# A change to a kernel

A Trainium2 kernel in raw Bass. Each change is traced through the code before it is run; then its result is given, and at the end why.

## The inputs

From the reference program:

~~~python
D_MODEL = 2048
BATCH = 1
SEQ = 256
DEPTH = 1
DEC_BATCH = 1
DEC_SEQ = 64
PAST_LEN = 128
CHUNK = 64
Q_BLOCK = 128
D_FF = 5632
SSM_WIDTH = D_MODEL // 2
SSM_GROUP = 16
SSM_GROUPS = SSM_WIDTH // SSM_GROUP
SSM_STATE = 64
MLA_HEADS = 16
QK_NOPE = 128
QK_ROPE = 64
V_DIM = 128
Q_LORA = 768
KV_LORA = 512
ROPE_THETA = 10000.0
MEM_TOKENS = 256
MEM_HEADS = 4
MEM_HEAD_DIM = 128
MEM_WIDTH = MEM_HEADS * MEM_HEAD_DIM
N_BRANCHES = 3
IN_SPLITS = (SSM_WIDTH,
             SSM_WIDTH + Q_LORA,
             SSM_WIDTH + Q_LORA + KV_LORA,
             SSM_WIDTH + Q_LORA + KV_LORA + QK_ROPE,
             SSM_WIDTH + Q_LORA + KV_LORA + QK_ROPE + MEM_WIDTH)
IN_COLS = IN_SPLITS[-1] + N_BRANCHES * D_MODEL
RMS_EPS = 1e-6
NEG_INF = -1e30
MLA_SCALE = (QK_NOPE + QK_ROPE) ** -0.5
MEM_SCALE = MEM_HEAD_DIM ** -0.5
kernel_name = "chunk_causal_s5_mla_memory_hybrid_step"
~~~

The reference program's inputs, by name, type and shape:

~~~text
x_prompt: float32 [1, 256, 2048]
x_sample: float32 [1, 64, 2048]
cache_kv_latent: float32 [1, 1, 128, 512]
cache_k_rope: float32 [1, 1, 128, 64]
cache_mem_k: float32 [1, 1, 256, 4, 128]
cache_mem_v: float32 [1, 1, 256, 4, 128]
state_ssm_re: float32 [1, 1, 64, 64]
state_ssm_im: float32 [1, 1, 64, 64]
mem_prompt: float32 [1, 256, 2048]
ffn1_norm: float32 [1, 2048]
ffn1_w_gate: float32 [1, 2048, 5632]
ffn1_w_up: float32 [1, 2048, 5632]
ffn1_w_down: float32 [1, 5632, 2048]
mix_norm: float32 [1, 2048]
w_in: float32 [1, 2048, 9024]
q_norm: float32 [1, 768]
w_uq: float32 [1, 768, 3072]
kv_norm: float32 [1, 512]
w_uk: float32 [1, 512, 2048]
w_uv: float32 [1, 512, 2048]
ssm_a_re: float32 [1, 64, 64]
ssm_a_im: float32 [1, 64, 64]
ssm_log_dt: float32 [1, 64]
ssm_b_re: float32 [1, 64, 64, 16]
ssm_b_im: float32 [1, 64, 64, 16]
ssm_c_re: float32 [1, 64, 16, 64]
ssm_c_im: float32 [1, 64, 16, 64]
ssm_d: float32 [1, 64, 16]
ssm_w_glu: float32 [1, 1024, 1024]
ssm_b_glu: float32 [1, 1024]
mem_norm: float32 [1, 2048]
w_mem_k: float32 [1, 2048, 512]
w_mem_v: float32 [1, 2048, 512]
w_br_ssm: float32 [1, 1024, 2048]
w_br_mla: float32 [1, 2048, 2048]
w_br_mem: float32 [1, 512, 2048]
w_out: float32 [1, 2048, 2048]
ffn2_norm: float32 [1, 2048]
ffn2_w_gate: float32 [1, 2048, 5632]
ffn2_w_up: float32 [1, 2048, 5632]
ffn2_w_down: float32 [1, 5632, 2048]
final_norm: float32 [2048]
~~~

## The kernel

This version passes the check below. Parts that the changes do not touch are left out, as marked.

~~~python
from contextlib import ExitStack, contextmanager
import numpy as np
import concourse.bass as bass
from concourse import mybir
F32 = mybir.dt.float32
F32R = mybir.dt.float32r
ACT = mybir.ActivationFunctionType
ALU = mybir.AluOpType
AX_X = mybir.AxisListType.X
P = 128
D = 2048
KD = D // P
N_P, N_S = 256, 64
N = N_P + N_S
PAST = 128
KEYS = N_P + PAST + N_S
D_FF = 5632
WIN = 512
FFN_BLOCKS = D_FF // WIN
SSM_W, Q_LORA, KV_LORA, ROPE, MEM_W = 1024, 768, 512, 64, 512
NOPE, HEADS, MEM_HEADS, HD = 128, 16, 4, 128
COL_Q = SSM_W
COL_KV = COL_Q + Q_LORA
COL_KR = COL_KV + KV_LORA
COL_QM = COL_KR + ROPE
COL_GATE = COL_QM + MEM_W
EPS = 1e-6
MLA_SCALE = (NOPE + ROPE) ** -0.5
MEM_SCALE = HD ** -0.5
S_TILES = 32
S_IT = 4
S_STEPS = S_TILES // S_IT
T_BLK = 4
B_P, B_S = N_P // T_BLK, N_S // T_BLK
BLKS = B_P + 1 + B_S
RAW, SPL = 3, 4
G_FFN1, G_MIX, G_FFN2, G_FIN, G_MEM, G_Q, G_KV, G_BGLU, G_D = 0, 16, 32, 48, 64, 80, 86, 90, 98
G_COLS = 98 + S_TILES
C_ID, C_PERM, C_COS, C_SIN, C_HALF, C_MASK = 0, 128, 256, 576, 896, 1024
C_COLS = 1280
# ... lines 41 to 43 left out
FFN_CH = 24 * FFN_BLOCKS
CH_MEM = 0
CH_FFN1 = CH_MEM + 16
CH_Z = CH_FFN1 + FFN_CH
CH_MLA = CH_Z + 56
CH_GLU = CH_MLA + 4 * 12
CH_MERGE = CH_GLU + 8
CH_FFN2 = CH_MERGE + 4 * 48
CH_END = CH_FFN2 + FFN_CH
GR_MEM = (0, 0)
GR_FFN1 = (1, 1)
GR_Z = (1 + 33, 1 + 33)
GR_MLA = (GR_Z[0] + 6, GR_Z[1] + 1)
GR_GLU = (GR_MLA[0] + 16, GR_MLA[1])
GR_MERGE = (GR_GLU[0] + 1, GR_GLU[1] + 1)
GR_FFN2 = (GR_MERGE[0] + 20, GR_MERGE[1] + 20)
GR_END = (GR_FFN2[0] + 33, GR_FFN2[1] + 33)
SQ = {"mem": 0, "ffn1": 8, "mix": 16, "q": 24, "kv": 27, "ffn2": 29, "fin": 37}
AP = {"mem": 0, "ffn1": 8, "mix": 16, "q": 24, "kv": 27, "mix2": 29, "ffn2": 37, "fin": 45}
NORM = {"mem": 0, "ffn1": 1, "mix": 2, "q": 3, "kv": 4, "ffn2": 5, "fin": 6}
MLA_LINKS, MERGE_LINKS = 12, 3
AT_MEM, AT_MLA = 0, MEM_HEADS
MLA_ATT = dict(
# ... lines 67 to 73 left out
MEM_ATT = dict(
# ... lines 75 to 81 left out
def build(nc, t_in, t_out):
    with ExitStack() as ctx:
        def psum(name, shape):
            return ctx.enter_context(nc.psum_tensor(name, shape, F32))
        def sem(name):
            return ctx.enter_context(nc.semaphore(name))
        BASE = 16512
        END = nc.sbuf_usable_end
        class Region:
            def __init__(self, at):
                self.at = at
            def take(self, name, cols, dt=F32):
                shape = [P] + (list(cols) if isinstance(cols, (list, tuple)) else [cols])
                size = 4
                for c in shape[1:]:
                    size *= c
                t = nc.alloc_sbuf_tensor_at(name, shape, dt, offset=self.at)
                self.at += (size + 31) // 32 * 32
                assert self.at <= END, (name, self.at, END)
                return t
        R = Region(BASE)
# ... lines 103 to 120 left out
        M = Region(n0)
# ... lines 122 to 125 left out
        M = Region(n0)
# ... lines 127 to 137 left out
        V = Region(v0)
# ... lines 139 to 142 left out
        B = Region(v16)
# ... lines 144 to 147 left out
        Z = Region(v16)
        cqT = Z.take("cqT", [6, N])
        ckvT = Z.take("ckvT", [4, N])
        krraw = Z.take("krraw", N)
        qmT = Z.take("qmT", [MEM_HEADS, N])
        S = Region(Z.at)
# ... lines 154 to 157 left out
        T = Region(v0 + 61440)
        ymhi = T.take("ymhi", [4, N], F32R)
        ymlo = T.take("ymlo", [4, N], F32R)
        T = Region(v0 + 71680)
# ... lines 162 to 172 left out
        S = Region(v0 + 39680)
# ... lines 174 to 176 left out
        T = Region(v0 + 71680)
        mhi = T.take("mhi", [4, N], F32R)
        mlo = T.take("mlo", [4, N], F32R)
        L = Region(h0)
# ... lines 181 to 202 left out
        U = Region(v0)
# ... lines 204 to 207 left out
        U = Region(v0 + 40960)
# ... lines 209 to 275 left out
        def wait(e, s, base, i=None, per=0):
            e.wait_ge(s, base if i is None else i * per + base)
        def rows(w, r0, n, c0, width):
            return w[bass.ds(r0, n * P), bass.ds(c0, width)].rearrange("(t p) c -> p t c", p=P)
        def load(e, c, src, n, width, i=None, per=0):
            slot = c % RAW
            if c >= RAW:
                wait(e, w_lo, c - RAW + 1, i, per)
            e.dma_start(raw[:, slot, 0:n * width].rearrange("p (t c) -> p t c", t=n), src).then_inc(raw_in[slot], 16)
        def round_w(e, c, size, i=None, per=0):
            slot = c % RAW
            wait(e, raw_in[slot], 16 * (c // RAW + 1), i, 16 * per // RAW)
            if c >= SPL:
                wait(e, w_used, c - SPL + 1, i, per)
            e.activation(whi[:, c % SPL, 0:size], raw[:, slot, 0:size], ACT.Copy).then_inc(w_hi, 1)
        def split_w(e, c, size, i=None, per=0):
            wait(e, w_hi, c + 1, i, per)
            e.tensor_tensor(wlo[:, c % SPL, 0:size], raw[:, c % RAW, 0:size],
                            whi[:, c % SPL, 0:size].bitcast(F32), ALU.subtract).then_inc(w_lo, 1)
        def three(e, out, hi_s, lo_s, hi_m, lo_m, start, stop):
            e.matmul(out, hi_s, hi_m, start=start, stop=False)
            e.matmul(out, hi_s, lo_m, start=False, stop=False)
            return e.matmul(out, lo_s, hi_m, start=False, stop=stop)
        def products(e, c, half, n, width, tiles, ahi, alo, k, first, last, cols=N, i=None, per=0):
            wait(e, w_lo, c + 1, i, per)
            s = c % SPL
            wh = whi[:, s, 0:n * width].rearrange("p (t c) -> p t c", t=n)
            wl = wlo[:, s, 0:n * width].rearrange("p (t c) -> p t c", t=n)
            for q in range(n):
                for m in range(tiles):
                    a, b = wh[:, q, m * P:(m + 1) * P], wl[:, q, m * P:(m + 1) * P]
                    ins = three(e, banks[:, 4 * half + m, 0:cols], a, b, ahi[:, k + q, 0:cols], alo[:, k + q, 0:cols],
                                first and q == 0, last and q == n - 1)
            ins.then_inc(w_used, 1)
        def token_products(e, c, half, n, tiles, ahi, alo, k, first, last, i=None, per=0):
            wait(e, w_lo, c + 1, i, per)
            s = c % SPL
            wh = whi[:, s, :].rearrange("p (t c) -> p t c", t=n)
            wl = wlo[:, s, :].rearrange("p (t c) -> p t c", t=n)
            for q in range(n):
                for m in range(tiles):
                    o = banks[:, 4 * half + m, :]
                    sl = slice(m * P, (m + 1) * P)
                    e.matmul(o, ahi[:, k + q, sl], wh[:, q, :], start=first and q == 0, stop=False)
                    e.matmul(o, alo[:, k + q, sl], wh[:, q, :], start=False, stop=False)
                    ins = e.matmul(o, ahi[:, k + q, sl], wl[:, q, :], start=False, stop=last and q == n - 1)
            ins.then_inc(w_used, 1)
        def ffn_order(first, last):
            g = [("gate", k) for k in range(8)]
            d = [("down", k) for k in range(8)]
            up = [("up", k) for k in range(8)]
            return g + up if first else d if last else g + d + up
        def ffn_stream(e, c0, visit):
            for j, (kind, k) in enumerate(ffn_order(True, False)):
                visit(c0 + j, kind, k, 0, None, 0, "head")
            with e.Fori(0, FFN_BLOCKS - 1) as i:
                for j, (kind, k) in enumerate(ffn_order(False, False)):
                    visit(c0 + 16 + j, kind, k, i, i, 24, "body")
            ce = c0 + 16 + 24 * (FFN_BLOCKS - 1)
            for j, (kind, k) in enumerate(ffn_order(False, True)):
                visit(ce + j, kind, k, FFN_BLOCKS - 1, None, 0, "tail")
        BR = [("ssm", 4, 2, D), ("mla", 8, 2, D + SSM_W), ("mem", 4, 1, D + SSM_W + HEADS * HD)]
        def merge_order(step):
            out, groups = [], [0, 0]
            def window(kind, b, chunks, first, half):
                out.extend((kind, b, first + k, half, groups[half]) for k in range(chunks))
                groups[half] += 1
            for b, (name, nch, n, row) in enumerate(BR):
                if step != "tail":
                    window("gate", b, 8, 0, 0)
                if b == 0 and step != "head":
                    for w in range(4):
                        window("out", 0, 2, 2 * w, 1 - w % 2)
                if step != "tail":
                    window("branch", b, nch, 0, 1)
            return out
        def merge_stream(e, visit, loop=None):
            c, g = CH_MERGE, GR_MERGE
            for j, item in enumerate(merge_order("head")):
                visit(c + j, item, None, "head", g)
            c, g = c + 40, (g[0] + 3, g[1] + 3)
            with (loop or (lambda: e.Fori(0, 3)))() as i:
                for j, item in enumerate(merge_order("body")):
                    visit(c + j, item, i, "body", g)
            c, g = c + 3 * 48, (g[0] + 15, g[1] + 15)
            for j, item in enumerate(merge_order("tail")):
                visit(c + j, item, None, "tail", g)
        Z_WIN = [(0, 512, 0), (512, 512, 1), (COL_Q, 512, 0), (COL_Q + 512, 256, 0), (COL_KV, 512, 0),
                 (COL_KR, 128, 0), (COL_QM, 512, 0)]
        S5_AT = 16 + 2
        def s5_slots(parts):
            at = {}
            for s in range(S_STEPS):
                for part, after in parts:
                    at.setdefault(min(S5_AT + 5 * s + after, 56), []).append((part, s))
            return at
        MLA_ORDER = ([("uq", un, k, n) for un in range(2) for k, n in ((0, 2), (2, 2), (4, 1), (5, 1))]
                     + [("uk", 0, 0, 2), ("uk", 0, 2, 2), ("uv", 0, 0, 2), ("uv", 0, 2, 2)])
        QW = 2 * (NOPE + ROPE)
        def size_of_mla(kind, n):
            return n * (QW if kind == "uq" else WIN)
        with nc.Block() as block:
            @block.sync
            def _(e):
                e.dma_start(s5p[:], t_in["s5p"]).then_inc(s5p_in, 16)
                for q in range(4):
                    e.dma_start(memT[:, 4 * q:4 * q + 4, :],
                                t_in["memT"][512 * q:512 * q + 512].rearrange("(t p) n -> p t n", p=P)).then_inc(mem_in[q], 16)
                e.dma_start(gains[:], t_in["gains"]).then_inc(const_in, 16)
                for k in range(3):
                    load(e, CH_MEM + k, rows(t_in["w_mem_k"], 256 * k, 2, 0, WIN), 2, WIN)
                e.dma_start(const[:], t_in["const"]).then_inc(const_in, 16)
                e.dma_start(x[:], t_in["xT"].rearrange("(t p) n -> p t n", p=P)).then_inc(x_in, 16)
                e.dma_start(mkT[:, :, 256:512], t_in["cmkT"].rearrange("(h p) n -> p h n", p=P)).then_inc(memkv_in, 16)
# ... lines 390 to 394 left out
                    def visit(c, kind, k, b, i, per, step):
                        w = t_in[f"{name}_w_{kind}"]
                        if kind == "down":
                            r0 = b * WIN + (k % 2) * 256
                            c_at = (k // 2) * WIN
                        else:
                            r0 = k * 256
                            c_at = 0 if step == "head" else b * WIN + WIN
                        if step == "body":
                            if kind == "down":
                                r0 = e.snap(r0)
                            else:
                                c_at = e.snap(c_at)
                        load(e, c, rows(w, r0, 2, c_at, WIN), 2, WIN, i, per)
                    ffn_stream(e, c0, visit)
                ffn_loads(CH_FFN1, "ffn1")
                e.wait_ge(half_free[0], 1)
                e.wait_ge(half_free[1], 1)
                e.dma_start(t_out["mkT"].rearrange("(h p) n -> p h n", p=P), mkT[:, :, 0:256]).then_inc(stored, 16)
                e.dma_start(t_out["mv"].rearrange("(t p) n -> p t n", p=P), mv[:, 0:2, :]).then_inc(stored, 16)
                def s5_load(s):
                    if s >= 2:
                        e.wait_ge(own_ready, s - 1)
                    e.dma_start(sw[s % 2][:], t_in["s5w"][:, s]).then_inc(s5_in[s % 2], 16)
                s5_load(0)
                s5_load(1)
                c = CH_Z
                for c_at, width, half in Z_WIN:
                    for k in range(8):
                        n = c - CH_Z
                        if n >= S5_AT + 10 - 3 and (n - S5_AT + 3) % 5 == 0 and (n - S5_AT + 3) // 5 < S_STEPS:
                            s5_load((n - S5_AT + 3) // 5)
                        w, at = (t_in["w_kr2"], 0) if width == 128 else (t_in["w_in"], c_at)
                        load(e, c, rows(w, 256 * k, 2, at, width), 2, width)
                        c += 1
                e.wait_ge(pv_out, MEM_HEADS)
                e.dma_start(past[:], t_in["platT"].rearrange("(t p) n -> p t n", p=P)).then_inc(past_in, 16)
                e.dma_start(kr[0:64, 0, N_P:N_P + PAST], t_in["pkrT"]).then_inc(past_in, 16)
                e.dma_start(kr[64:128, 1, N_P:N_P + PAST], t_in["pkrT"]).then_inc(past_in, 16)
                e.wait_ge(hf_ready, AP["kv"] + 2)
                e.dma_start(t_out["latT"].rearrange("(t p) n -> p t n", p=P), latf[:]).then_inc(lat_out, 16)
                e.wait_ge(kr_rotated, 1)
                e.dma_start(t_out["krT"], krot[0:64, :]).then_inc(lat_out, 16)
                e.wait_ge(ycur_ready, S_STEPS)
                e.dma_start(t_out["states"], states[:]).then_inc(stored, 16)
                with e.Fori(0, 4) as i:
                    for j, (kind, un, k, n) in enumerate(MLA_ORDER):
                        width = QW if kind == "uq" else WIN
                        c_at = e.snap(i * 2 * QW + un * QW) if kind == "uq" else e.snap(i * WIN)
                        load(e, CH_MLA + j, rows(t_in["w_" + kind], k * P, n, c_at, width), n, width, i, 12)
                for w in range(2):
                    for k in range(4):
# ... lines 447 to 471 left out
            def _(e):
                def squares(name, src, pairs, cols=N, groups=None, first_half=0):
                    for p in range(pairs):
                        if name == "mem" and p % 2 == 0:
                            e.wait_ge(mem_in[p // 2], 16)
                        if groups and p % 2 == 0:
                            w = p // 2
                            h = (w + first_half) % 2
                            e.wait_ge(half_free[h], groups[h] - (1 if w < 2 else 0))
                        if p >= 4 or SQ[name]:
                            e.wait_ge(sq_used, SQ[name] + max(p - 3, 0))
                        e.activation(sqs[p % 4][:, :, 0:cols], src[:, 2 * p:2 * p + 2, :], ACT.Square).then_inc(sq_ready, 1)
                def root(name, out, cols=N):
                    e.wait_ge(mean_ready, 2 * NORM[name] + 2)
                    e.activation(out[:, 0:cols], mean[:, 0:cols], ACT.Sqrt).then_inc(rstd_ready, 1)
                def round_h(name, out, pairs, cols=N, first=0, src=hf):
                    for p in range(first, pairs):
                        e.wait_ge(hf_ready, AP[name] + p + 1)
                        e.activation(out[:, 2 * p:2 * p + 2, 0:cols], src[:, p % 2, :, 0:cols], ACT.Copy).then_inc(hf_hi, 1)
                e.wait_ge(s5p_in, 16)
                e.activation(s5v[:, V_DT], s5p[:, S_LDT], ACT.Exp).then_inc(s5_exp, 1)
# ... lines 493 to 513 left out
                def ffn(name, c0, gr):
# ... lines 515 to 520 left out
                    def silu(c_last, i, per, body):
                        wait(e, w_used, c_last + 1, i, per)
                        if body:
                            wait(e, half_free[1], gr[1] + 1, i, 3)
                        for m in range(4):
                            ins = e.activation(silu_g[:, m], banks[:, m, 0:N], ACT.Silu)
                        ins.then_inc(half_free[0], 1)
                    def visit(c, kind, k, b, i, per, step):
                        if c >= c0 + (4 if name == "ffn1" else 3):
                            round_w(e, c, 2 * WIN, i, per)
                        if step == "head" and kind == "up" and k == 2:
                            silu(c - 3, i, per, False)
                        if step == "body" and kind == "down" and k == 2:
                            silu(c - 3, i, per, True)
                    ffn_stream(e, c0, visit)
# ... lines 536 to 540 left out
                round_h("mix", hhi, 8)
                def s5_act(part, s):
                    b = s % 2
                    if part == "pad_b":
                        e.wait_ge(pq_ready, s + 1)
                        if s == 0:
                            e.wait_ge(pads_set, 3)
                        else:
                            e.wait_ge(own_ready, s)
                        for g in range(2):
                            r = slice(64 * g, 64 * g + 64)
                            for k in range(T_BLK):
                                ins = e.activation(bp[r, :, :, k, 16 * g:16 * g + 16], pq[b][r, :, T_BLK - 1 - k, 0],
                                                   ACT.Copy)
                        ins.then_inc(b_padded, 1)
                    elif part == "pad_q":
                        if s >= 1:
                            e.wait_ge(s5_y, s)
                        for g in range(2):
                            r = slice(64 * g, 64 * g + 64)
                            for z in range(2):
                                ins = e.activation(qp[r, z, :, :, 16 * g:16 * g + 16].rearrange("p i j h -> p j i h"),
                                                   pq[b][r, z, :, 1], ACT.Copy)
                        ins.then_inc(q_padded, 1)
                    elif part == "turned":
                        e.wait_ge(s5_turned, s + 1)
                        if s >= 1:
                            e.wait_ge(bu_ready, s)
                        for z in range(2):
                            ins = e.activation(pT[:, z], banks[:, 4 + z, :].rearrange("p (i m) -> p i m", i=S_IT),
                                               ACT.Copy)
                        ins.then_inc(pT_set, 1)
                    elif part == "own":
                        e.wait_ge(own_ready, s + 1)
                        if s >= 1:
                            e.wait_ge(s5_y, s)
                        own = banks[:, 6, 384:512].rearrange("p (i h) -> p i h", i=S_IT)
                        for k in range(T_BLK):
                            for j in range(k, T_BLK):
                                r = 32 * (T_BLK - 1 - (j - k))
                                ins = e.activation(tz[32 * k:32 * k + 32, :, 32 * j:32 * j + 32], own[r:r + 32],
                                                   ACT.Copy)
                        ins.then_inc(tz_set, 1)
                    else:
                        e.wait_ge(ycur_ready, s + 1)
                        e.activation(u4[:, S_IT * s:S_IT * s + S_IT, :], ycur[:],
                                     ACT.Gelu_apprx_tanh).then_inc(gelu_ready, 1)
                s5_at = s5_slots([("gelu", 12), ("pad_b", 2), ("turned", 3), ("own", 4), ("pad_q", 5)])
                def drain(w):
                    e.wait_ge(w_used, CH_Z + 8 * (w + 1))
                    n = Z_WIN[w][1] // P
                    src = banks[:, 0:n, 0:N] if n > 1 else banks[:, 0, 0:N]
                    e.activation(z_out[w - 2], src, ACT.Copy).then_inc(half_free[0], 1)
                z_out = [cqT[:, 0:4], cqT[:, 4:6], ckvT[:], krraw[:], qmT[:]]
                for n in range(56):
                    w = n // 8 - 1
                    if n % 8 == 3 and w >= 2:
                        drain(w)
                    for part, s in s5_at.get(n, []):
                        s5_act(part, s)
                    if n >= 3:
                        round_w(e, CH_Z + n, 2 * Z_WIN[n // 8][1])
                after = dict(gelu=12, pad_b=2, turned=3, own=4, pad_q=5)
                rest = sorted(s5_at[56], key=lambda a: 5 * a[1] + after[a[0]])
                for part, s in rest:
                    if part == "gelu" and s == S_STEPS - 2:
                        drain(6)
                    s5_act(part, s)
                def softmax(att, p_sb, h, i=None):
                    wait(e, max_ready, h + 1, i, 4)
                    for t, (q0, nq, k0, nk, bank, col) in enumerate(att["tiles"]):
                        ins = e.activation(p_sb[0:nq, att["pcols"][t]:att["pcols"][t] + nk],
                                           banks[0:nq, bank, col:col + nk], ACT.Exp, scale=att["scale"],
                                           bias=stats[0:nq, 1, t:t + 1], accum_out=stats[0:nq, 2, t:t + 1])
                    ins.then_inc(exp_ready, 1)
                for h in range(MEM_HEADS):
                    softmax(MEM_ATT, mem_p[h % 2], AT_MEM + h)
                squares("q", cqT, 3)
                root("q", rstd)
                round_h("q", cqhi, 3)
                e.wait_ge(w_used, CH_MLA)
                squares("kv", ckvT, 2)
                root("kv", rstd)
                for p in range(2):
                    e.wait_ge(hf_ready, AP["kv"] + p + 1)
                    for q in range(2):
# ... lines 627 to 643 left out
                def glu_gate(w):
                    e.wait_ge(w_used, CH_GLU + 4 * w + 4)
                    for m in range(4):
                        ins = e.activation(sgl[:, 4 * w + m], banks[:, 4 * w + m, 0:N], ACT.Sigmoid,
                                           bias=gains[:, G_BGLU + 4 * w + m:G_BGLU + 4 * w + m + 1])
                    ins.then_inc(half_free[w], 1)
# ... lines 650 to 655 left out
                def merge_act(c, item, i, step, g):
                    kind, b, k, half, before = item
                    n = BR[b][2] if kind == "branch" else 2
                    if c >= CH_MERGE + 3:
                        round_w(e, c, n * WIN, i, 48)
                    first = kind == "out" if b == 0 and step == "body" else kind == "branch"
                    if step != "tail" and first and k == 2:
                        wait(e, w_used, c - 2, i, 48)
                        if b == 0 and step == "head":
                            e.wait_ge(ys_split, 1)
                        wait(e, half_free[1], g[1] + (before if b else 0), i, 5)
# ... lines 667 to 674 left out
            def _(e):
# ... lines 676 to 678 left out
                e.memset(tz[:], 0.0).then_inc(pads_set, 1)
                def split_h(name, out, hi, pairs, cols=N, first=0, src=hf):
                    for p in range(first, pairs):
                        e.wait_ge(hf_hi, AP[name] + p + 1)
                        e.tensor_tensor(out[:, 2 * p:2 * p + 2, 0:cols], src[:, p % 2, :, 0:cols],
                                        hi[:, 2 * p:2 * p + 2, 0:cols].bitcast(F32), ALU.subtract).then_inc(hf_lo, 1)
                for c in range(3):
                    split_w(e, CH_MEM + c, 2 * WIN)
# ... lines 687 to 691 left out
                def ffn_splits(c0, done):
                    def visit(c, kind, k, b, i, per, step):
                        if c >= c0 + done:
                            split_w(e, c, 2 * WIN, i, per)
                    ffn_stream(e, c0, visit)
# ... lines 697 to 733 left out
            def _(e):
                def sums(name, pairs, cols=N, bank=0):
                    for p in range(pairs):
                        e.wait_ge(sq_ready, SQ[name] + p + 1)
                        for q in range(2):
                            ins = e.matmul(banks[:, bank, 0:cols], ones[:], sqs[p % 4][:, q, 0:cols],
                                           start=p == 0 and q == 0, stop=p == pairs - 1 and q == 1)
                        ins.then_inc(sq_used, 1)
                def window(half, c0, name, ahi, alo, tiles, width, kpairs, group, base=CH_MEM, cols=N, norm=None):
                    for k in range(kpairs):
                        if k == 0 and group:
                            e.wait_ge(half_free[half], group)
                        if norm is not None:
                            e.wait_ge(hf_lo, AP[norm] + k + 1)
                        products(e, c0 + k, half, 2, width, tiles, ahi, alo, 2 * k, k == 0, k == kpairs - 1, cols)
# ... lines 749 to 755 left out
                def ffn(name, c0, gr):
# ... lines 757 to 761 left out
                    def visit(c, kind, k, b, i, per, step):
                        if kind in ("gate", "up"):
                            half = 0 if kind == "gate" else 1
                            if step == "head" and kind == "gate":
                                e.wait_ge(hf_lo, AP[name] + k + 1)
                            if step == "head" and kind == "up" and k == 0:
                                e.wait_ge(half_free[1], gr[1])
                                e.wait_ge(mean_ready, 2 * NORM[name] + 1)
                            if k == 0 and step == "body":
                                wait(e, half_free[half], gr[half] + (1 if kind == "gate" else 3), i, 3)
                            products(e, c, half, 2, WIN, 4, hhi, hlo, 2 * k, k == 0, k == 7, N, i, per)
                        else:
                            w = k // 2
                            half = (1, 0, 1, 0)[w] if step == "body" else (0, 1, 0, 1)[w]
                            if k % 2 == 0:
                                if w == 0:
                                    if step == "body":
                                        wait(e, prod_lo, sbase + 1, i, 1)
                                    else:
                                        e.wait_ge(prod_lo, sbase + FFN_BLOCKS)
                                if step == "body":
                                    wait(e, half_free[half], gr[half] + (1, 2, 2, 3)[w], i, 3)
                                else:
                                    e.wait_ge(half_free[half], gr[half] + 3 * (FFN_BLOCKS - 1) + 1 + w // 2)
                            products(e, c, half, 2, WIN, 4, phi, plo, 2 * (k % 2), k % 2 == 0, k % 2 == 1, N, i, per)
# ... lines 787 to 791 left out
                seen = list(GR_Z)
                def s5_pe(part, s):
                    ident = const[:, C_ID:C_ID + P]
                    if part == "A":
                        e.wait_ge(b_padded, s + 1)
                        if s == 0:
                            e.wait_ge(half_free[1], GR_Z[1] + 1)
                        else:
                            e.wait_ge(pT_set, s)
                        if s >= 2:
                            e.wait_ge(ycur_ready, s - 1)
                        for z in range(2):
                            for i in range(S_IT):
                                ins = e.transpose(banks[:, 4 + z, i * P:(i + 1) * P],
                                                  bp[:, z, i].rearrange("p k h -> p (k h)"), ident)
                        ins.then_inc(s5_turned, 1)
                        if s >= 1:
                            e.wait_ge(bu_read, s)
                            e.wait_ge(tz_set, s)
                        for i in range(S_IT):
                            for z in range(2):
                                ins = e.matmul(banks[:, 6, 384 + 32 * i:384 + 32 * i + 32],
                                               bp[:, z, i].rearrange("p k h -> p (k h)"),
                                               sw[s % 2][:, 4 + 2 * z:6 + 2 * z].rearrange("p a i h -> p (a i h)")
                                               [:, 32 * i:32 * i + 32], start=z == 0, stop=z == 1)
                        ins.then_inc(own_ready, 1)
                    elif part == "B":
                        if s == 0:
                            e.wait_ge(half_free[0], GR_Z[0] + 1)
                        e.wait_ge(pT_set, s + 1)
                        e.wait_ge(tz_set, s + 1)
                        for z in range(2):
                            for i in range(S_IT):
                                ins = e.matmul(banks[:, 6 + z, BLKS * i:BLKS * i + BLKS], pT[:, z, i],
                                               u4[:, S_IT * s + i, :], start=True, stop=True)
                        ins.then_inc(bu_ready, 1)
                    else:
                        e.wait_ge(s5_x, s + 1)
                        e.wait_ge(q_padded, s + 1)
                        if s + 1 < S_STEPS:
                            e.wait_ge(pT_set, s + 2)
                        for i in range(S_IT):
                            o = banks[:, 4, BLKS * i:BLKS * i + BLKS]
                            for z in range(2):
                                e.matmul(o, qp[:, z, i].rearrange("p k h -> p (k h)"), xs[:, z, i, 0:BLKS],
                                         start=z == 0, stop=False)
                            ins = e.matmul(o, tz[:, i], u4[:, S_IT * s + i, :], start=False, stop=True)
                        ins.then_inc(s5_y, 1)
                s5_at = s5_slots([("C", 6), ("A", 0), ("B", 3)])
                for w, (c_at, width, half) in enumerate(Z_WIN):
                    for k in range(8):
                        for part, s in s5_at.get(8 * w + k, []):
                            s5_pe(part, s)
                        if k == 0:
                            e.wait_ge(half_free[half], seen[half])
                            seen[half] += 1
                        if w == 0:
                            e.wait_ge(hf_lo, AP["mix"] + k + 1)
                        products(e, CH_Z + 8 * w + k, half, 2, width, width // P, hhi, hlo, 2 * k, k == 0, k == 7)
                for part, s in sorted(s5_at[56], key=lambda a: 5 * a[1] + dict(A=0, B=3, C=6)[a[0]]):
                    s5_pe(part, s)
                def score(att, h0_, h, keys, queries, extra, i=None):
                    if h0_ + h >= 1:
                        wait(e, exp_ready, h0_ + h, i, 4)
                    for t, (q0, nq, k0, nk, bank, col) in enumerate(att["tiles"]):
                        ops = [(queries[:, h, q0:q0 + nq], keys[:, h, k0:k0 + nk])] + extra(h, t, q0, nq, k0, nk)
                        for n_, (a, b) in enumerate(ops):
                            ins = e.matmul(banks[0:nq, bank, col:col + nk], a, b, start=n_ == 0,
                                           stop=n_ == len(ops) - 1)
                    ins.then_inc(scores, 1)
                def turn(att, h0_, h, p_sb, i=None):
                    wait(e, p_ready, h0_ + h + 1, i, 4)
                    if h0_ + h >= 1:
                        wait(e, pT_ready, h0_ + h, i, 4)
                    for t, kk, nk, bank, col in att["turns"]:
                        nq = att["tiles"][t][1]
                        at = att["pcols"][t] + kk
                        ins = e.transpose(banks[0:nk, bank, col:col + nq], p_sb[h % 2][0:nq, at:at + nk],
                                          const[0:nq, C_ID:C_ID + nq])
                    ins.then_inc(p_turned, 1)
                def weigh(att, h0_, h, values, pT, i=None):
                    wait(e, pT_ready, h0_ + h + 1, i, 4)
                    if h0_ + h >= 1:
                        wait(e, pv_out, h0_ + h, i, 4)
                    for vt, nr, pc, nq, oc, st, sp_ in att["pv"]:
                        ins = e.matmul(banks[:, att["pv_bank"], oc:oc + nq], values[0:nr, vt, h * HD:(h + 1) * HD],
                                       pT[0:nr, pc:pc + nq], start=st, stop=sp_, skip_group_check=True)
                    ins.then_inc(pv_done, 1)
                e.wait_ge(half_free[0], GR_MLA[0])
                e.wait_ge(half_free[1], GR_MLA[1])
                e.wait_ge(ycur_ready, S_STEPS)
                e.wait_ge(memkv_in, 32)
                for h in range(MEM_HEADS + 1):
                    if h < MEM_HEADS:
                        score(MEM_ATT, AT_MEM, h, mkT, qmT, lambda h, t, q0, nq, k0, nk: [])
                    if h >= 1:
                        turn(MEM_ATT, AT_MEM, h - 1, mem_p)
                        weigh(MEM_ATT, AT_MEM, h - 1, mv, mem_pT)
                e.wait_ge(pv_out, MEM_HEADS)
                e.matmul(banks[:, 5, 0:N], const[:, C_PERM:C_PERM + P], krraw[:], start=True, stop=True).then_inc(kr_turned, 1)
                sums("q", 3)
                e.wait_ge(mean_ready, 2 * NORM["q"] + 1)
# ... lines 894 to 899 left out
                def extra(h, t, q0, nq, k0, nk):
                    ops = [(qrope[:, h // 2, q0:q0 + nq], kr[:, h % 2, k0:k0 + nk])]
                    if t < 2:
                        m0 = C_MASK + (128 if t == 0 else 0)
                        ops.append((const[0:1, C_HALF:C_HALF + nq], const[0:1, m0:m0 + nk]))
                    return ops
                def attend(part, h, base, i=None):
                    if part == "S":
                        if h == 0:
                            wait(e, half_free[0], GR_MLA[0] + base - AT_MLA + 4, i, 4)
                            wait(e, q_rotated, (base - AT_MLA) // 2 + 2, i, 2)
                        score(MLA_ATT, base, h, kn, qn, extra, i)
                    elif part == "T":
                        turn(MLA_ATT, base, h, mla_p, i)
                    else:
                        weigh(MLA_ATT, base, h, vv, mla_pT, i)
                def mla_pass(first, i=None):
# ... lines 917 to 919 left out
                    for j, (kind, un, k, n) in enumerate(MLA_ORDER):
                        c = CH_MLA + 12 * n_pass + j
                        for part in beside.get(j, []):
                            attend(part[0], int(part[1]), AT_MLA, i)
                        if j == 10:
# ... lines 925 to 972 left out
            def _(e):
                links = [0, None, 0]
                def link(ins):
                    links[0] += 1
                    ins.then_inc(dve_link, 1)
                    wait(e, dve_link, links[0], links[1], links[2])
                @contextmanager
                def loop(trips, links_a_pass):
                    start = links[0]
                    with e.Fori(0, trips) as i:
                        links[1:] = [i, links_a_pass]
                        yield i
                    assert links[0] - start == links_a_pass, (links[0] - start, links_a_pass)
                    links[0] = start + trips * links_a_pass
                    links[1:] = [None, 0]
                def mean_inv(name, pairs, dim, cols=N, bank=0):
                    e.wait_ge(sq_used, SQ[name] + pairs)
                    e.tensor_scalar(mean[:, 0:cols], banks[:, bank, 0:cols], 1.0 / dim, EPS, ALU.mult,
                                    ALU.add).then_inc(mean_ready, 1)
                    e.wait_ge(mean_ready, 2 * NORM[name] + 1)
                    e.reciprocal(mean[:, 0:cols], mean[:, 0:cols]).then_inc(mean_ready, 1)
                def apply(name, src, rs, g, pairs, cols=N, out=hf):
                    for p in range(pairs):
                        if AP[name] + p >= 2:
                            e.wait_ge(hf_lo, AP[name] + p - 1 if name != "fin" else AP[name])
                        if name == "fin" and p >= 2:
                            e.wait_ge(y_out[p % 2], 16 * (p // 2))
                        for q in range(2):
                            t = 2 * p + q
                            ins = e.scalar_tensor_tensor(out=out[:, p % 2, q, 0:cols], in0=src[:, t, 0:cols],
                                                         scalar=gains[:, g + t:g + t + 1], in1=rs[:, 0:cols],
                                                         op0=ALU.mult, op1=ALU.mult)
                        ins.then_inc(hf_ready, 1)
                def tt(out, a, b, op):
                    link(e.tensor_tensor(out, a, b, op))
                def ts(out, a, s1, op0, s2=None, op1=ALU.bypass):
                    link(e.tensor_scalar(out, a, s1, s2, op0, op1))
# ... lines 1010 to 1056 left out
                def square(c2, s2, c, s, t):
                    tt(c2, c, c, ALU.mult)
                    tt(t, s, s, ALU.mult)
                    tt(s2, c, s, ALU.mult)
                    tt(c2, c2, t, ALU.subtract)
                    ts(s2, s2, 2.0, ALU.mult)
# ... lines 1063 to 1091 left out
                def add_down(half, w, scale, i=None, per=0):
                    for m in range(4):
                        ins = e.scalar_tensor_tensor(out=x[:, 4 * w + m], in0=banks[:, 4 * half + m, 0:N], scalar=scale,
                                                     in1=x[:, 4 * w + m], op0=ALU.mult, op1=ALU.add)
                    ins.then_inc(half_free[half], 1)
# ... lines 1097 to 1104 left out
                    def visit(c, kind, k, b, i, per, step):
                        body = step == "body"
                        if kind == "up" and k == 7:
                            wait(e, half_free[0], gr[0] + (2 if body else 1), i, 3)
                            wait(e, w_used, c + 1, i, per)
                            for m in range(4):
                                ins = e.tensor_tensor(prod[:, m], banks[:, 4 + m, 0:N], silu_g[:, m], ALU.mult)
                            ins.then_inc(half_free[1], 1)
                            wait(e, half_free[1], gr[1] + (4 if body else 1), i, 3)
                            e.tensor_copy(phi[:], prod[:]).then_inc(prod_hi, 1)
                            wait(e, prod_hi, base + (2 if body else 1), i, 1)
                            e.tensor_tensor(plo[:], prod[:], phi[:].bitcast(F32), ALU.subtract).then_inc(prod_lo, 1)
                        if kind == "down" and k % 2 == 1:
                            w = k // 2
                            half = (1, 0, 1, 0)[w] if body else (0, 1, 0, 1)[w]
                            wait(e, w_used, c + 1, i, per)
                            add_down(half, w, 0.5)
# ... lines 1122 to 1135 left out
                    def factor(row, step, n):
                        a = s5v[:, row:row + 2, own] if step else s5v[:, row:row + 1, own]
                        a = a.rearrange("p r (i o) -> p r i o", o=1)
                        return a.broadcast_to([P, n, S_IT, 16])
                    def four(dst, src_re, src_im, f_a, f_b, f_c, ops):
                        n = src_re.shape[1]
                        t0 = s_t[:].rearrange("p i c -> p (i c)")[:, 0:64 * n].rearrange("p (r i h) -> p r i h", i=S_IT, h=16)
                        t1 = s_t2[:].rearrange("p i c -> p (i c)")[:, 0:64 * n].rearrange("p (r i h) -> p r i h", i=S_IT, h=16)
                        e.tensor_tensor(dst[0], src_re, f_a, ALU.mult)
                        e.tensor_tensor(t0, src_im, f_b, ALU.mult)
                        e.tensor_tensor(dst[1], src_im, f_c, ALU.mult)
                        link(e.tensor_tensor(t1, src_re, f_b, ALU.mult))
                        e.tensor_tensor(dst[0], dst[0], t0, ops[0])
                        return e.tensor_tensor(dst[1], dst[1], t1, ops[1])
# ... lines 1150 to 1210 left out
                def outputs(s):
                    own = slice(S_IT * s, S_IT * s + S_IT)
                    if s >= 1:
                        e.wait_ge(gelu_ready, s)
                    link(e.tensor_tensor(s_t[:], u4[:, own, :], grow(gains[:, G_D + S_IT * s:G_D + S_IT * s + S_IT], BLKS),
                                         ALU.mult))
                    e.wait_ge(s5_y, s + 1)
                    e.tensor_tensor(ycur[:], banks[:, 4, 0:S_IT * BLKS].rearrange("p (i n) -> p i n", i=S_IT), s_t[:],
                                    ALU.add).then_inc(ycur_ready, 1)
                    e.wait_ge(ycur_ready, s + 1)
# ... lines 1221 to 1240 left out
                def biggest(att, h0_, h, i=None):
                    wait(e, scores, h0_ + h + 1, i, 4)
                    for t, (q0, nq, k0, nk, bank, col) in enumerate(att["tiles"]):
                        ins = e.reduce_max(stats[0:nq, 0, t:t + 1], banks[0:nq, bank, col:col + nk], AX_X)
                    link(ins)
                    e.tensor_scalar(stats[:, 1, 0:3], stats[:, 0, 0:3], -att["scale"], None,
                                    ALU.mult).then_inc(max_ready, 1)
                def normalise(att, h0_, h, p_sb, i=None):
                    wait(e, exp_ready, h0_ + h + 1, i, 4)
                    link(e.reciprocal(stats[:, 3, 0:3], stats[:, 2, 0:3]))
                    for t, (q0, nq, k0, nk, bank, col) in enumerate(att["tiles"]):
                        a = p_sb[h % 2][0:nq, att["pcols"][t]:att["pcols"][t] + nk]
                        ins = e.tensor_scalar(a, a, stats[0:nq, 3, t:t + 1], None, ALU.mult)
                    ins.then_inc(p_ready, 1)
                def take_turned(att, h0_, h, pT, i=None):
                    wait(e, p_turned, h0_ + h + 1, i, 4)
                    for nr, a, b, bank, col in att["copies"]:
                        ins = e.tensor_copy(pT[0:nr, a:b], banks[0:nr, bank, col:col + b - a])
                    ins.then_inc(pT_ready, 1)
                def take_out(att, h0_, h, o, i=None):
                    wait(e, pv_done, h0_ + h + 1, i, 4)
                    src = banks[:, att["pv_bank"], 0:N]
                    if len(o.shape) == 3:
                        src = src.rearrange("p (o n) -> p o n", o=1)
                    e.tensor_copy(o, src).then_inc(pv_out, 1)
                def heads(att, h0_, p_sb, pT, out):
                    biggest(att, h0_, 0)
                    for h in range(4):
                        normalise(att, h0_, h, p_sb)
                        if h < 3:
                            biggest(att, h0_, h + 1)
                        take_turned(att, h0_, h, pT)
                        take_out(att, h0_, h, out(h))
# ... lines 1274 to 1296 left out
                for p in range(2):
# ... lines 1298 to 1301 left out
                    ins.then_inc(hf_ready, 1)
                e.wait_ge(gelu_ready, S_STEPS)
                e.wait_ge(hf_lo, AP["q"] + 3)
                e.wait_ge(sq_used, SQ["kv"] + 2)
# ... lines 1306 to 1315 left out
                def take_window(group, base, i=None):
                    wait(e, w_used, CH_MLA + 12 * base + (4, 8, 10, 12)[group], i, 12)
                    if group < 2:
                        e.tensor_copy(qn[:, 2 * group:2 * group + 2, :], banks[:, 0:2, 0:N])
                        ins = e.tensor_copy(qraw[:, group], banks[:, 2, 0:N])
                    elif group == 2:
                        ins = e.tensor_copy(kn[:], banks[:, 0:4, 0:KEYS])
                    else:
                        ins = e.tensor_copy(vv[:], banks[:, 0:4, :])
                    ins.then_inc(half_free[0], 1)
                def rotate(un, base, i=None):
                    tt(qrope[:, un], qraw[:, un], cos, ALU.mult)
                    wait(e, q_turned, 2 * base + un + 1, i, 2)
                    tt(mean[:], banks[:, 5 - un, 0:N], sin, ALU.mult)
                    e.tensor_tensor(qrope[:, un], qrope[:, un], mean[:], ALU.add).then_inc(q_rotated, 1)
                    if un == 0:
                        wait(e, q_rotated, 2 * base + 1, i, 2)
# ... lines 1333 to 1337 left out
                with loop(3, MLA_LINKS) as i:
                    at = e.snap(i * 4)
                    A = AT_MLA
# ... lines 1341 to 1407 left out
_OUT = {"yT": (D, N), "latT": (KV_LORA, N), "krT": (ROPE, N), "mkT": (MEM_W, 256), "mv": (256, MEM_W),
        "states": (P, 4, S_TILES)}
def _constants():
# ... lines 1411 to 1420 left out
    c[:, C_COS:C_COS + N] = np.tile(np.cos(ang), (4, 1))
    c[:, C_SIN:C_SIN + N] = np.tile(np.sin(ang), (4, 1))
# ... lines 1423 to 1425 left out
def kernel(**inp):
# ... lines 1427 to 1430 left out
    d4 = np.tile(a["ssm_d"].reshape(S_TILES, 32), (1, T_BLK))
# ... lines 1432 to 1438 left out
    def steps(v):
        return v.reshape(S_TILES, P, 16).transpose(1, 0, 2).reshape(P, S_STEPS, S_IT, 16)
    def apart(v):
        out = np.zeros((2, 64, S_STEPS, S_IT, 2, 16), np.float32)
        w = v.reshape(S_STEPS, S_IT, 2, 64, 16)
        for g in range(2):
            out[g, :, :, :, g] = w[:, :, g].transpose(2, 0, 1, 3)
        return out.reshape(P, S_STEPS, 2, S_IT, 16)
# ... lines 1447 to 1469 left out
    for name, v in arrays.items():
        feed["i_" + name] = np.ascontiguousarray(v)
        t_in[name] = nc.dram_tensor("i_" + name, v.shape, F32, kind="ExternalInput").ap()
    t_out = {n: nc.dram_tensor("o_" + n, s, F32, kind="ExternalOutput").ap() for n, s in _OUT.items()}
# ... lines 1474 to 1477 left out
    cut = lambda v: (v[None, :N_P], v[None, N_P:])
# ... lines 1479 to 1484 left out
~~~

## The check

Each version is built for the chip and then run in the instruction-level simulator with its race detector on. The run must end, and the outputs must be finite and agree with the reference within bounds. A version can fail by a data race, a semaphore race, a deadlock, NaN or inf, wrong values, a read of memory that it has not written, or a refusal by the build. The simulator fills memory that was never written with NaN and refuses most reads of bytes that still belong to an earlier tile. The race detector takes semaphore waits and drains, with what follows from them, as order. Queue order serves between TensorE's matmuls and transposes, except in the row-tile case below; on another engine it does not order a compute instruction's write after an earlier compute instruction's read, whatever the distance. It also counts as data races, when nothing orders them, two engines on one PSUM bank and 32-partition quadrant, reads included; two matmuls from different row tiles of one tiling mode into one bank and quadrant; and two Pool instructions in which different Q7 cores both read or both write the same 16 partitions, the cores being counted from each operand's start partition. A wait on an engine's compute instruction covers its earlier compute instructions. Most reads of SBUF or PSUM bytes last written under another tensor's name are refused, padding included.

## Change 1, to the kernel above

~~~diff
--- before.py
+++ after.py
@@ -360,15 +360,26 @@
             c, g = c + 3 * 48, (g[0] + 15, g[1] + 15)
             for j, item in enumerate(merge_order("tail")):
                 visit(c + j, item, None, "tail", g)
-        Z_WIN = [(0, 512, 0), (512, 512, 1), (COL_Q, 512, 0), (COL_Q + 512, 256, 0), (COL_KV, 512, 0),
-                 (COL_KR, 128, 0), (COL_QM, 512, 0)]
-        S5_AT = 16 + 2
+        Z_WIN = [(0, 512, 0), (512, 512, 1), (COL_Q + 512, 256, 0), (COL_KR, 128, 0), (COL_Q, 512, 0),
+                 (COL_KV, 512, 0), (COL_QM, 512, 0)]
+        z_cols = [width for _, width, _ in Z_WIN[2:] for _ in range(8)]
+        S5_GAP = 3.5 * WIN
+        def z_chunk(cols):
+            n = 0
+            while n < 40 and sum(z_cols[:n]) < cols:
+                n += 1
+            return 16 + n
+        S5_B = [z_chunk(1.6 * WIN + S5_GAP * s) for s in range(S_STEPS)]
+        S5_C = [z_chunk(1.6 * WIN + S5_GAP * s + 2.3 * WIN) for s in range(S_STEPS)]
+        S5_A = [16] + [z_chunk(1.6 * WIN + S5_GAP * s - 2 * WIN) for s in range(1, S_STEPS)]
         def s5_slots(parts):
-            at = {}
-            for s in range(S_STEPS):
-                for part, after in parts:
-                    at.setdefault(min(S5_AT + 5 * s + after, 56), []).append((part, s))
-            return at
+            at, rest = {}, []
+            for n, part, s in sorted(parts, key=lambda a: a[0]):
+                if n < 56:
+                    at.setdefault(n, []).append((part, s))
+                else:
+                    rest.append((part, s))
+            return at, rest
         MLA_ORDER = ([("uq", un, k, n) for un in range(2) for k, n in ((0, 2), (2, 2), (4, 1), (5, 1))]
                      + [("uk", 0, 0, 2), ("uk", 0, 2, 2), ("uv", 0, 0, 2), ("uv", 0, 2, 2)])
         QW = 2 * (NOPE + ROPE)
@@ -422,8 +433,9 @@
                 for c_at, width, half in Z_WIN:
                     for k in range(8):
                         n = c - CH_Z
-                        if n >= S5_AT + 10 - 3 and (n - S5_AT + 3) % 5 == 0 and (n - S5_AT + 3) // 5 < S_STEPS:
-                            s5_load((n - S5_AT + 3) // 5)
+                        for s in range(2, S_STEPS):
+                            if n == min(S5_A[s - 2] + 6, S5_A[s]):
+                                s5_load(s)
                         w, at = (t_in["w_kr2"], 0) if width == 128 else (t_in["w_in"], c_at)
                         load(e, c, rows(w, 256 * k, 2, at, width), 2, width)
                         c += 1
@@ -585,13 +597,19 @@
                         e.wait_ge(ycur_ready, s + 1)
                         e.activation(u4[:, S_IT * s:S_IT * s + S_IT, :], ycur[:],
                                      ACT.Gelu_apprx_tanh).then_inc(gelu_ready, 1)
-                s5_at = s5_slots([("gelu", 12), ("pad_b", 2), ("turned", 3), ("own", 4), ("pad_q", 5)])
+                parts = []
+                for s in range(S_STEPS):
+                    last = max(S5_A[s], S5_C[s - 1]) if s else S5_A[s]
+                    parts += [(S5_A[s] + 2, "pad_b", s), (S5_A[s] + 3, "turned", s), (last + 3, "own", s),
+                              (last + 4, "pad_q", s), (S5_C[s] + 6, "gelu", s)]
+                parts.append((59, "drain", 6))
+                s5_at, s5_rest = s5_slots(parts)
                 def drain(w):
                     e.wait_ge(w_used, CH_Z + 8 * (w + 1))
                     n = Z_WIN[w][1] // P
                     src = banks[:, 0:n, 0:N] if n > 1 else banks[:, 0, 0:N]
                     e.activation(z_out[w - 2], src, ACT.Copy).then_inc(half_free[0], 1)
-                z_out = [cqT[:, 0:4], cqT[:, 4:6], ckvT[:], krraw[:], qmT[:]]
+                z_out = [cqT[:, 4:6], krraw[:], cqT[:, 0:4], ckvT[:], qmT[:]]
                 for n in range(56):
                     w = n // 8 - 1
                     if n % 8 == 3 and w >= 2:
@@ -600,12 +618,11 @@
                         s5_act(part, s)
                     if n >= 3:
                         round_w(e, CH_Z + n, 2 * Z_WIN[n // 8][1])
-                after = dict(gelu=12, pad_b=2, turned=3, own=4, pad_q=5)
-                rest = sorted(s5_at[56], key=lambda a: 5 * a[1] + after[a[0]])
-                for part, s in rest:
-                    if part == "gelu" and s == S_STEPS - 2:
-                        drain(6)
-                    s5_act(part, s)
+                for part, s in s5_rest:
+                    if part == "drain":
+                        drain(s)
+                    else:
+                        s5_act(part, s)
                 def softmax(att, p_sb, h, i=None):
                     wait(e, max_ready, h + 1, i, 4)
                     for t, (q0, nq, k0, nk, bank, col) in enumerate(att["tiles"]):
@@ -837,7 +854,10 @@
                                          start=z == 0, stop=False)
                             ins = e.matmul(o, tz[:, i], u4[:, S_IT * s + i, :], start=False, stop=True)
                         ins.then_inc(s5_y, 1)
-                s5_at = s5_slots([("C", 6), ("A", 0), ("B", 3)])
+                parts = []
+                for s in range(S_STEPS):
+                    parts += [(S5_C[s], "C", s), (S5_A[s], "A", s), (S5_B[s], "B", s)]
+                s5_at, s5_rest = s5_slots(parts)
                 for w, (c_at, width, half) in enumerate(Z_WIN):
                     for k in range(8):
                         for part, s in s5_at.get(8 * w + k, []):
@@ -848,7 +868,7 @@
                         if w == 0:
                             e.wait_ge(hf_lo, AP["mix"] + k + 1)
                         products(e, CH_Z + 8 * w + k, half, 2, width, width // P, hhi, hlo, 2 * k, k == 0, k == 7)
-                for part, s in sorted(s5_at[56], key=lambda a: 5 * a[1] + dict(A=0, B=3, C=6)[a[0]]):
+                for part, s in s5_rest:
                     s5_pe(part, s)
                 def score(att, h0_, h, keys, queries, extra, i=None):
                     if h0_ + h >= 1:
~~~

### Trace

1. The diff, hunk by hunk.
 - `Z_WIN` is reordered: after the two S5 input windows come 256, 128, 512, 512, 512 columns, all on half 0. `S5_A`, `S5_B`, `S5_C` become chunk tables. `s5_slots` now returns `(at, rest)` and sorts on `a[0]` alone.
 - Sync: `s5_load(s)` moves to chunk `min(S5_A[s - 2] + 6, S5_A[s])`; touches `sw`, `own_ready`, `s5_in`.
 - ACT: new slots for pad_b, turned, own, pad_q, gelu and the last drain; `z_out` reordered.
 - ACT tail: loops over `s5_rest`.
 - PE: A, B, C slots come from the tables; the tail loops over `s5_rest`. Touches banks 4 to 7, `s5_turned`, `own_ready`, `bu_ready`, `s5_y`, `pT_set`.

2. Does the window reorder put each result in the right place? `drain(w)` writes `z_out[w - 2]` from `n = Z_WIN[w][1] // P` banks. w=2: 256 columns, 2 banks, `cqT[:, 4:6]`. w=3: 128 columns, `krraw`, one bank, and `width == 128` still selects `w_kr2`. w=4: `cqT[:, 0:4]`; w=5: `ckvT`; w=6: `qmT`, four banks each. COL_Q+512 belongs to tiles 4 and 5. Shapes and meanings match, so this closes.

3. The tables. `z_cols` is 8 of 256, 8 of 128, 24 of 512: the sum is 2048 at n=8, 3072 at n=16, then 512 each. `z_chunk` returns 16 plus the smallest n whose sum reaches the argument. S5_GAP = 1792.
 - B arguments 819.2 + 1792s: chunks 20, 29, 35, 39, 42, 46, 49, 53.
 - C arguments 1996.8 + 1792s: chunks 24, 34, 37, 41, 44, 48, 51, 55.
 - A: 16, then 1792s - 204.8: chunks 23, 33, 37, 40, 44, 47, 51.
 Check of the two that meet at 37: C for s=2 needs 5580.8; n=20 gives 5120 and n=21 gives 5632, so 37. A for s=3 needs 5171.2; 5120 is short, 5632 reaches it, so 37.

4. Do the S5 weight loads all occur once? s=2: min(22, 33) = 22; s=3: min(29, 37) = 29; s=4: min(39, 40) = 39; s=5: 43; s=6: 46; s=7: 50. Each is a chunk below 56, met once, in increasing order. `e.wait_ge(own_ready, s - 1)` for s=3 at chunk 29 needs A1, placed before chunk 23. A1 needs pad_b of s=1 on ACT at 25, behind `round_w` of chunk 24, which needs only chunk 20 used. Sync has loaded past that point, so no stop here.

5. PE order. The parts list is built per s as `(S5_C[s], "C", s), (S5_A[s], "A", s), (S5_B[s], "B", s)`, and the sort compares only `a[0]`; Python's sort is stable. The result is A0 B0 A1 C0 B1 A2 C1 B2, then at 37 the two equal entries in insertion order: C2 (added with s=2) before A3 (added with s=3). Later ties repeat it: at 44 C4 before A5, and at 51 C6 before A7. In the old schedule A stood at 18+5s and C at 24+5s, so A(s+1) at 23+5s always preceded C(s).

6. Does PE get as far as C2? First steps: A0 at 16 waits `half_free[1]` at `GR_Z[1] + 1` and `b_padded` 1; pad_b 0 is at ACT slot 18, behind only `round_w` of chunk 17, which needs chunk 13 used. B0 at 20 waits `pT_set` 1 and `tz_set` 1, from turned 0 and own 0 at ACT 19. C0 at 24 waits `pT_set` 2: turned 1 is at ACT 26, its `s5_turned` 2 comes from A1 at 23, already issued, and `round_w` of 25 needs only chunk 21. So C0 passes so far as ACT goes.
 C1 at 34 waits `pT_set` 3: turned 2 at ACT 36 needs A2 at 33, issued. The drain of w=3 at ACT 35 needs `w_used` through chunk 31, done. B2 at 35 waits `tz_set` 3: own 2 is at ACT 37 (last = max(33, 34) = 34, plus 3) and waits `s5_y` 2 from C1, done. DVE's recurrence is partly left out, and is unchanged by the diff.

7. Can C2's waits be met? C's branch reads `e.wait_ge(s5_x, s + 1)`, `e.wait_ge(q_padded, s + 1)`, then `if s + 1 < S_STEPS: e.wait_ge(pT_set, s + 2)`. For s=2 that is `pT_set` at 4. The increment is on ACT, once per step: `ins.then_inc(pT_set, 1)` in part "turned", guarded by `e.wait_ge(s5_turned, s + 1)`. The fourth increment is turned of s=3, which waits `s5_turned` at 4. `s5_turned` is incremented by `ins.then_inc(s5_turned, 1)` after A's transposes, once per step; the fourth comes from A3. A3 is behind C2 in PE's stream. The Trainium skill's TensorE page states that only LDWEIGHTS is pulled ahead and that matmuls stay in program order, and the wait itself holds the stream, so A3 cannot start.
 The cycle: PE at C2 waits for ACT's turned 3; ACT waits for PE's A3; A3 stands behind C2.

8. Could another increment lift `pT_set` to 4? A waits `e.wait_ge(pT_set, s)` for bank 4 to be drained by the previous step, B waits `pT_set` at s+1, so the counter means one increment per step; every printed increment is that one. The wait in C also has a purpose: C writes `banks[:, 4, ...]`, which A(s+1) filled with transposes that ACT must copy out first. No printed line offers a second source.

9. Remaining places. ACT's slots for s=3 are pad_b 39, turned 40, own 40, pad_q 41; turned precedes own by insertion, so ACT itself is ordered. `("drain", 6)` at 59: gelu 6 is at 57 and gelu 7 at 61, so it stands between them in `s5_rest`, as before. C7 skips the `pT_set` wait. Up to chunk 37, bank 4 is ordered: A2 waits `ycur_ready` 1 for DVE's read of C0, and C1 waits `pT_set` 3 for ACT's read of A2. No new race is shown before the stop.

10. Weighing. The certain fault is the tie at chunk 37: PE issues C2 ahead of A3, and C2 waits on what only A3 can release. It does not depend on timing. Nothing in the printed lines shows an earlier race or a build refusal. The forecast is a deadlock in the Z phase, with PE, ACT and then the rest waiting for ever.

Verdict before the run: it deadlocks (chance of passing: 3 in 100).

### Result

The version deadlocked.

~~~text
DeadlockException: Deadlock detected!
simulate(): machine quiescent with 53 timeline(s) still parked — deadlock:
  core 0 I-12950: parked on SemWait { wait: SyncWait { sync_type: semaphore, id: 162, ant_name: Some("s5_y"), wait_mode: sem_ge_imm, wait_value: Some(3), wait_reg: None }, receive_overhead_ns: 7 }
  core 0 I-2020: parked on SemWait { wait: SyncWait { sync_type: semaphore, id: 155, ant_name: Some("s5_turned"), wait_mode: sem_ge_imm, wait_value: Some(4), wait_reg: None }, receive_overhead_ns: 4 }
  core 0 I-3573: parked on SemWait { wait: SyncWait { sync_type: semaphore, id: 114, ant_name: Some("w_hi"), wait_mode: sem_ge_imm, wait_value: Some(321), wait_reg: None }, receive_overhead_ns: 35 }
[cut]
~~~

## Trying a fix

Steps 5 and 7 found this tie. `s5_turned` at 4 is ACT's turned 3; `s5_y` at 3, likely DVE's `outputs(2)`, needs C2; `w_hi` at 321 is Z chunk 40, behind turned 3. The message is cut. A must precede C also at 44 and 51.

~~~diff
--- before.py
+++ after.py
@@ -855,7 +855,7 @@
                             ins = e.matmul(o, tz[:, i], u4[:, S_IT * s + i, :], start=False, stop=True)
                         ins.then_inc(s5_y, 1)
-                parts = []
+                parts = [(S5_A[s], "A", s) for s in range(S_STEPS)]
                 for s in range(S_STEPS):
-                    parts += [(S5_C[s], "C", s), (S5_A[s], "A", s), (S5_B[s], "B", s)]
+                    parts += [(S5_C[s], "C", s), (S5_B[s], "B", s)]
                 s5_at, s5_rest = s5_slots(parts)
                 for w, (c_at, width, half) in enumerate(Z_WIN):
~~~

All A parts are now inserted first, so the stable sort puts A3, A5 and A7 ahead of C2, C4 and C6, which restores the old sequence on PE. ACT's turned parts stand at most three slots past the C that waits for them, within the four weight slots. Gelu 1 now follows pad_b 3, yet needs only C1. The left-out DVE order and its pairing with gelu are the remaining risk, judged small. Chance of passing: 88 in 100.

The patched version passed the check.

The run confirms that A ahead of C at a shared slot frees PE; the patched version was not run on a chip. It cures the fault and keeps the new windows and slots; a second sort key in `s5_slots` would also serve, if it puts A before C and keeps ACT's turned before own, which share slot 40 for step 3. Gelu 1 does not need "only C1": `outputs(1)`, which gives its `ycur_ready` 2, waits for gelu 0 too. The forecast left the left-out DVE order open as a risk; the pass shows no fault there.

## Why change 1 failed

The deciding rule is in the code's waits: a wait cannot precede, in one stream, the only increment that leads to it. Before the change the slots were A(s+1) at 23+5s and C(s) at 24+5s, with the same key in the tail, so no sort had to break a tie between them. A chip would hang too: the same waits form the cycle there (not run).

The trace in hindsight. Step 5 decided it, with step 7 closing the cycle; the chunk tables recount correctly. Step 9 is false where it says the drain "stands between them, as before": it does stand between gelu 6 (57) and gelu 7 (61), but the earlier kernel ran `drain(6)` before gelu 6, at `part == "gelu" and s == S_STEPS - 2`. This does not touch the cause, and the patched version passed with the drain in its new place. The failing run settles that C0 and C1 completed, since ACT reached turned 3, whose slot follows own 2's wait on `s5_y` 2. Step 6 rested on the left-out recurrence; the pass of the patched version bears it out.

To carry over. When a schedule of cross-engine parts is rebuilt from computed slots, list the slots, find the equal ones, and check that the sort puts each part that gives an increment before the part in the same stream that waits on what follows from it.
